# A change to a kernel

A Trainium2 kernel in Tile. Each change is traced through the code before it is run; then its result is given, and at the end why.

## The inputs

From the reference program:

~~~python
D_MODEL = 1024
BATCH = 1
SEQ = 512
DEPTH = 2
MEM_LEN = 256
BLOCK_Q = 128
H_A = 8
DH_A = 64
DC_A = 128
H_IDX = 8
DH_IDX = 64
TOPK_MAX = 256
H_SB = 8
DH_SB = 64
C_CONV = 512
CONV_W = 3
W_A = H_A * DH_A
W_SB = H_SB * DH_SB
W_BRANCH = 512
N_BRANCH = 3
H_X = 4
DH_X = 128
D_FF = 2816
N_BUCKETS = 32
MAX_DISTANCE = 128
DN_ALPHA = (2 * DEPTH) ** 0.25
DN_BETA = (8 * DEPTH) ** -0.25
LN_EPS = 1e-5
N_LN = 4
SPLITS = (W_A, DC_A, H_IDX * DH_IDX, DH_IDX, H_IDX, W_SB, W_SB, W_SB,
          C_CONV, C_CONV, C_CONV, D_MODEL, D_MODEL, D_MODEL)
P_TOTAL = sum(SPLITS)
kernel_name = "hybrid_dsa_stickbreak_shortconv_gated"
_drawn_inputs = setup_inputs
def setup_inputs(seed: int = 0) -> dict:
    key = jax.random.key(seed)
    ks = jax.random.split(key, 20)
    n = jax.random.normal
    f32 = jnp.float32
    return {
        "x": n(ks[0], (BATCH, SEQ, D_MODEL), f32),
        "mem": n(ks[1], (BATCH, MEM_LEN, D_MODEL), f32),
        "ln_g": 1.0 + 0.01 * n(ks[2], (DEPTH, N_LN, D_MODEL), f32),
        "ln_b": 0.01 * n(ks[3], (DEPTH, N_LN, D_MODEL), f32),
        "ffn_w_in": n(ks[4], (DEPTH, 2, D_MODEL, 2 * D_FF), f32) * D_MODEL ** -0.5,
        "ffn_w_out": n(ks[5], (DEPTH, 2, D_FF, D_MODEL), f32) * (D_FF ** -0.5 * DN_BETA),
        "w_mix_in": n(ks[6], (DEPTH, D_MODEL, P_TOTAL), f32) * D_MODEL ** -0.5,
        "b_gate": 0.01 * n(ks[7], (DEPTH, N_BRANCH, D_MODEL), f32),
        "kv_norm_g": 1.0 + 0.01 * n(ks[8], (DEPTH, DC_A), f32),
        "w_uk": n(ks[9], (DEPTH, H_A, DH_A, DC_A), f32) * DH_A ** -0.5,
        "w_uv": n(ks[10], (DEPTH, H_A, DC_A, DH_A), f32) * DC_A ** -0.5,
        "conv_w": n(ks[11], (DEPTH, CONV_W, C_CONV), f32) * CONV_W ** -0.5,
        "w_branch": n(ks[12], (DEPTH, N_BRANCH, W_BRANCH, D_MODEL), f32) * W_BRANCH ** -0.5,
        "w_mix_out": n(ks[13], (DEPTH, D_MODEL, D_MODEL), f32) * (D_MODEL ** -0.5 * DN_BETA),
        "xa_wq": n(ks[14], (DEPTH, D_MODEL, H_X * DH_X), f32) * D_MODEL ** -0.5,
        "xa_wkv": n(ks[15], (DEPTH, D_MODEL, 2 * H_X * DH_X), f32) * D_MODEL ** -0.5,
        "xa_wo": n(ks[16], (DEPTH, H_X * DH_X, D_MODEL), f32) * ((H_X * DH_X) ** -0.5 * DN_BETA),
        "rel_bias": 0.1 * n(ks[17], (N_BUCKETS, H_A), f32),
    }
def setup_inputs(seed=0):
    import zlib
    import numpy as np
    out = dict(_drawn_inputs(seed))
    spreads = {}
    factors = {'b_gate': 8.0, 'kv_norm_g': 8.0, 'rel_bias': 8.0}
    for name, (base, spread) in spreads.items():
        noise = np.random.default_rng([zlib.crc32(name.encode()), seed]).standard_normal(out[name].shape)
        drawn = base * np.exp(spread * noise) if base else spread * noise
        out[name] = __import__('jax').numpy.asarray(drawn.astype(out[name].dtype))
    for name, factor in factors.items():
        out[name] = (out[name] * factor).astype(out[name].dtype)
    return out
~~~

## The kernel

This version passes the check below.

~~~python
import math
from contextlib import ExitStack
import concourse.bass as bass
import concourse.tile as tile
from concourse import mybir
from concourse._compat import with_exitstack
F32 = mybir.dt.float32
F32R = mybir.dt.float32r
AF = mybir.ActivationFunctionType
OP = mybir.AluOpType
AX = mybir.AxisListType
DEPTH, S, D, M = 2, 512, 1024, 256
DFF = 2816
NJ = DFF // 128
NT = S // 128
KD = D // 128
H = 8
HX = 4
EPS = 1e-5
ALPHA = (2 * DEPTH) ** 0.25
IDX_SCALE = (8 ** -0.5) * (64 ** -0.5)
TOPK = 128
FAR = 1e30
LOW = 1e38
TAKEN = -3e38
CUT = -2e38
SKEW = 384
@with_exitstack
def trunk_kernel(ctx: ExitStack, tc: tile.TileContext, x_in, xt_in, mem_in, ln_g, ln_b, ffn_in, ffn_out,
                 mix_in, b_gate, kv_g, w_u, conv_w, branch, mix_out, xa_q, xa_k, xa_v, xa_o,
                 rel_bias, onehot, out):
    nc = tc.nc
    V, A, G, PE = nc.vector, nc.scalar, nc.gpsimd, nc.tensor
    consts = ctx.enter_context(tc.tile_pool(name="consts", bufs=1))
    big = ctx.enter_context(tc.tile_pool(name="big", bufs=1))
    wp = ctx.enter_context(tc.tile_pool(name="wp", bufs=1))
    ar = ctx.enter_context(tc.tile_pool(name="ar", bufs=1))
    small = ctx.enter_context(tc.tile_pool(name="small", bufs=8))
    psum = ctx.enter_context(tc.tile_pool(name="psum", bufs=1, space=bass.MemoryType.PSUM))
    dram = ctx.enter_context(tc.tile_pool(name="dram", bufs=1, space=bass.MemoryType.DRAM))
    NBUF = {"A": 28, "B": 14, "C": 8, "D": 4, "T": 4, "G": 3}
    NBANK = {"Z": 2, "O": 2, "X": 2, "P": 2}
    def sb(tag, dt=F32, shape=(128, 512)):
        return ar.tile(list(shape), dt, name=f"a{tag}", tag=tag, bufs=NBUF[tag])
    def pair(tag, shape=(128, 512)):
        return sb(tag, F32R, shape), sb(tag, F32R, shape)
    def bank(tag, shape=(128, 512)):
        return psum.tile(list(shape), F32, name=f"p{tag}", tag=tag, bufs=NBANK[tag])
    def sm(n=1, tag="s1"):
        return small.tile([128, n], F32, name=tag, tag=tag, bufs=8 if tag in ("mx", "sums", "m8") else 4)
    def f(ap):
        return ap.bitcast(F32)
    def mm3(o, lhs, rhs, start, stop, late_rhs=False):
        lh, ll = lhs
        rh, rl = rhs
        PE.matmul(o, lh, rh, start=start, stop=False)
        if late_rhs:
            PE.matmul(o, ll, rh, start=False, stop=False)
            PE.matmul(o, lh, rl, start=False, stop=stop)
        else:
            PE.matmul(o, lh, rl, start=False, stop=False)
            PE.matmul(o, ll, rh, start=False, stop=stop)
    def split(dst, src):
        h, l = dst
        A.copy(h, src)
        V.tensor_sub(l, src, f(h))
    def cut(hl, *idx):
        return tuple(t[idx] for t in hl)
    def wst(n=1024):
        return wp.tile([128, 1152], F32, name="wst", tag="wst", bufs=3)[:, :n]
    def load_unit(src):
        st = wst()
        nc.sync.dma_start(st, src)
        return st
    def unit_pieces(src, n):
        st = wst()
        hl = [wp.tile([128, 1024], F32R, name=t, tag=t, bufs=4) for t in ("wh", "wl")]
        for i in range(n):
            c = (slice(None), slice(i * 1024 // n, (i + 1) * 1024 // n))
            nc.sync.dma_start(st[c], src[c])
            split(cut(hl, *c), st[c])
            yield hl
    def unit(src, ahead=3000):
        with tc.high_priority(offset=ahead):
            st = load_unit(src)
            h = wp.tile([128, 1024], F32R, name="wh", tag="wh", bufs=4)
            l = wp.tile([128, 1024], F32R, name="wl", tag="wl", bufs=4)
            A.copy(h, st)
            V.tensor_sub(l, st, f(h))
        return h, l
    ident = consts.tile([128, 128], F32, name="ident")
    G.memset(ident, 0.0)
    G.affine_select(out=ident, in_=ident, pattern=[[-1, 128]], compare_op=OP.not_equal, fill=1.0,
                    base=0, channel_multiplier=1)
    lowmask = consts.tile([128, 128], F32, name="lowmask")
    G.memset(lowmask, 0.0)
    G.affine_select(out=lowmask, in_=lowmask, pattern=[[-1, 128]], compare_op=OP.is_ge, fill=LOW,
                    base=0, channel_multiplier=1)
    neghalf = consts.tile([128, 4], F32, name="neghalf")
    G.memset(neghalf, -0.5)
    bg = consts.tile([128, DEPTH, 3, KD], F32, name="bg")
    nc.gpsimd.dma_start(bg, b_gate)
    G.tensor_scalar(bg, bg, 0.5, None, op0=OP.mult)
    cw = consts.tile([128, DEPTH, 3, 4], F32, name="cw")
    nc.gpsimd.dma_start(cw, conv_w)
    kvg = consts.tile([128, DEPTH, 128], F32, name="kvg")
    nc.gpsimd.dma_start(kvg, bass.AP(tensor=kv_g.tensor, offset=kv_g.offset,
                                     ap=[[0, 128], [128, DEPTH], [1, 128]]))
    X = {}
    def load_x():
        for tb in range(NT):
            for hf in range(2):
                X[tb, hf] = sb("A")
                nc.scalar.dma_start(X[tb, hf], x_in[tb * 128:(tb + 1) * 128, hf * 512:(hf + 1) * 512])
    xT = {}
    def new_xT():
        xT["h"] = big.tile([128, KD, S], F32R, name="xTh", tag="xTh")
        xT["l"] = big.tile([128, KD, S], F32R, name="xTl", tag="xTl")
    xr = {}
    def build_xT(tb, tag="X", raw=False):
        for c2 in range(2):
            p = bank(tag, (128, 4, 128))
            for i in range(4):
                PE.transpose(p[:, i, :], X[tb, c2][:, i * 128:(i + 1) * 128], ident)
            s = (slice(None), slice(4 * c2, 4 * c2 + 4), slice(tb * 128, (tb + 1) * 128))
            split((xT["h"][s], xT["l"][s]), p)
            for kp in (2 * c2, 2 * c2 + 1) if raw else ():
                if tb % 2 == 0:
                    xr[tb // 2, kp] = sb("A", shape=(128, 2, 256))
                A.copy(xr[tb // 2, kp][:, :, tb % 2 * 128:tb % 2 * 128 + 128], p[:, kp % 2 * 2:kp % 2 * 2 + 2, :])
    def proj(ps, w, t0=0, n=S):
        for k in range(KD):
            mm3(ps[:, t0:t0 + n], cut(w, slice(None), slice(k * 128, (k + 1) * 128)),
                (xT["h"][:, k, t0:t0 + n], xT["l"][:, k, t0:t0 + n]), k == 0, k == KD - 1)
    def proj_first(blocks):
        for t0 in (0, 256):
            for ps, w in blocks:
                proj(ps, w, t0, 256)
    vdr = dram.tile([H, 128, SKEW], F32, name="vdr")
    vrow = dram.tile([H, SKEW], F32, name="vrow")
    def bias_rows():
        oh = sb("T")[:32, :SKEW]
        nc.gpsimd.dma_start(oh, onehot)
        ohr = sb("T", F32R)[:32, :SKEW]
        V.tensor_copy(ohr, oh)
        rb = sb("T")[:32, :128]
        G.memset(rb, 0.0)
        nc.gpsimd.dma_start(rb[:, :H], rel_bias)
        rbs = cut(pair("G"), slice(0, 32), slice(0, 128))
        split(rbs, rb)
        p = bank("X")
        for i in range(2):
            PE.matmul(p[:, :SKEW], rbs[i], ohr, start=i == 0, stop=i == 1)
        t = sb("T")
        A.copy(t[:H, :SKEW], p[:H, :SKEW])
        far = sm(1, "far")
        V.tensor_copy(far[:H], t[:H, 0:1])
        V.tensor_scalar(t[:H, :SKEW], t[:H, :SKEW], far[:H], -1.0, op0=OP.subtract, op1=OP.mult)
        nc.gpsimd.dma_start(vrow, t[:H, :SKEW])
        nc.gpsimd.dma_start(vdr, vrow[:, None, :].to_broadcast([H, 128, SKEW]))
    def ln_load(l, i):
        gb = []
        for src in (ln_g, ln_b):
            for hf in range(2):
                t = sb("T")
                nc.scalar.dma_start(t, bass.AP(tensor=src.tensor, offset=src.offset + (l * 4 + i) * D + hf * 512,
                                               ap=[[0, 128], [1, 512]]))
                gb.append(t)
        return gb
    def resid(tb, hf, ps, coef, st):
        V.scalar_tensor_tensor(X[tb, hf], ps, coef, X[tb, hf], op0=OP.mult, op1=OP.add)
        V.bn_stats(st[:, hf, :], X[tb, hf])
    def layer_norm(tb, st, gb, final, tag="X", raw=False):
        mv = sm(2, "mv")
        V.bn_aggr(mv, st)
        rs = sm(1, "rs")
        G.tensor_scalar(rs, mv[:, 1:2], EPS / (ALPHA * ALPHA), None, op0=OP.add)
        G.tensor_tensor(rs, rs, neghalf[:, :1], op=OP.pow)
        for hf in range(2):
            c = slice(hf * 512, (hf + 1) * 512)
            V.scalar_tensor_tensor(X[tb, hf], X[tb, hf], mv[:, 0:1], gb[hf], op0=OP.subtract, op1=OP.mult)
            V.scalar_tensor_tensor(X[tb, hf], X[tb, hf], rs, gb[2 + hf], op0=OP.mult, op1=OP.add)
            if final:
                nc.scalar.dma_start(out[tb * 128:(tb + 1) * 128, c], X[tb, hf])
        if not final:
            build_xT(tb, tag, raw)
    def out_blocks(lhs, src, coef, l, i):
        nu = len(lhs) // 2
        gb = ln_load(l, i)
        new_xT()
        ws = [[unit(src(hf, u)) for u in range(nu)] for hf in range(2)]
        for tb in range(NT):
            st = small.tile([128, 2, 6], F32, name="st", tag="st", bufs=6)
            for hf in range(2):
                acc = bank("PZOX"[tb])
                for j in range(2 * nu):
                    mm3(acc, cut(lhs[j], slice(None), slice(tb * 128, (tb + 1) * 128)),
                        cut(ws[hf][j // 2], slice(None), slice(j % 2 * 512, (j % 2 + 1) * 512)),
                        j == 0, j == 2 * nu - 1)
                resid(tb, hf, acc, coef, st)
            layer_norm(tb, st, gb, False, "XPOX"[tb], True)
    def out_product(n, lhs_of, src, coef, l, i, hold, final=False, raw=False):
        lhs = []
        nu = n // 2
        sts = [small.tile([128, 2, 6], F32, name="st", tag="st", bufs=6) for _ in range(NT)]
        def step(acc, tb, u, w):
            for i2 in range(2):
                j = 2 * u + i2
                mm3(acc, cut(lhs[j], slice(None), slice(tb * 128, (tb + 1) * 128)),
                    cut(w, slice(None), slice(i2 * 512, (i2 + 1) * 512)), j == 0, j == n - 1)
        for hf in range(2):
            if hf == 1:
                gb = ln_load(l, i)
            accs = [bank("ZZOO"[tb]) for tb in range(NT)]
            held = []
            for u in range(nu):
                w = unit(src(hf, u))
                if hf == 0:
                    lhs += [lhs_of(2 * u), lhs_of(2 * u + 1)]
                if hf == 1 and u >= nu - hold:
                    held.append((u, w))
                    continue
                for tb in range(NT):
                    step(accs[tb], tb, u, w)
            if hf == 1 and not final:
                new_xT()
            for tb in range(NT):
                for u, w in held:
                    step(accs[tb], tb, u, w)
                resid(tb, hf, accs[tb], coef, sts[tb])
                if hf == 1:
                    layer_norm(tb, sts[tb], gb, final, "PXXX"[tb], raw)
    def token_sums():
        T = [[pair("B" if i < 3 or kp == 0 else "C", (128, 2, 256)) for kp in range(2)] for i in range(4)]
        t = [[sb("A", shape=(128, 2, 256)) for _ in range(2)] for _ in range(4)]
        for i in range(4):
            for kp in range(2):
                x11, x12, x21, x22 = xr[0, kp], xr[1, kp], xr[0, 2 + kp], xr[1, 2 + kp]
                if i == 0:
                    V.tensor_sub(t[0][kp], x11, x12)
                elif i == 1:
                    V.scalar_tensor_tensor(t[1][kp], t[0][kp], -1.0, x22, op0=OP.mult, op1=OP.subtract)
                elif i == 2:
                    V.tensor_sub(t[2][kp], x22, x12)
                else:
                    V.scalar_tensor_tensor(t[3][kp], t[1][kp], -1.0, x21, op0=OP.mult, op1=OP.subtract)
                split(T[i][kp], t[i][kp])
        xr.clear()
        return T
    def weight_sums(src_a, src_b):
        with tc.high_priority(offset=3000):
            lo, hi = (slice(None), slice(0, 512)), (slice(None), slice(512, 1024))
            a = load_unit(src_a)
            b = load_unit(src_b)
            b1 = b[hi]
            wa, s12, s34 = ([wp.tile([128, 1024], F32R, name=t, tag=t, bufs=4) for t in ("wh", "wl")]
                            for _ in range(3))
            split(wa, a)
            s1, s3 = sb("T"), sb("T")
            V.tensor_add(s1, b[lo], b[hi])
            V.tensor_add(s3, a[lo], b[lo])
            s2, s4 = sb("T"), sb("T")
            V.tensor_add(s2, s1, a[lo])
            split(cut(s12, *hi), s2)
            split(cut(s12, *lo), s1)
            split(cut(s34, *lo), s3)
            V.tensor_add(s4, a[hi], s2)
            split(cut(s34, *hi), s4)
            w22 = pair("D")
            split(w22, b1)
        return {"11": cut(wa, *lo), "12": cut(wa, *hi), "22": w22, "s1": cut(s12, *lo), "s2": cut(s12, *hi),
                "s3": cut(s34, *lo), "s4": cut(s34, *hi)}
    def glu(j, pa, pb, gT):
        t = sb("G")
        A.activation(t, pa, AF.Silu)
        gT.append(sb("A" if j < 20 else "C"))
        V.tensor_mul(gT[j], pb, t)
    def ffn(l, k, final=False, pre=None):
        gT = []
        first = []
        for j in range(2):
            for ab in range(2):
                first.append((bank("PZ"[j]), pre.pop(0) if pre else unit(ffn_in[l, k, j, ab])))
        T = token_sums()
        proj_first(first)
        for j in range(2):
            glu(j, first[2 * j][0], first[2 * j + 1][0], gT)
        def plain(j, tag):
            ps = []
            for ab in range(2):
                w = unit(ffn_in[l, k, j, ab])
                ps.append(bank(tag))
                proj(ps[-1], w)
            glu(j, ps[0], ps[1], gT)
        def product(o, w, rhs):
            for kb in range(4):
                mm3(o, cut(w, slice(None), slice(kb * 128, kb * 128 + 128)), rhs(kb),
                    kb == 0, kb == 3)
        def quadrant(kh, th):
            return lambda kb: tuple(xT[c][:, 4 * kh + kb, th * 256:th * 256 + 256] for c in "hl")
        def token_sum(i):
            return lambda kb: cut(T[i][kb // 2], slice(None), kb % 2, slice(None))
        plain(2, "P")
        for j in range(3, NJ - 1):
            w = weight_sums(ffn_in[l, k, j, 0], ffn_in[l, k, j, 1])
            p1, p26, p57, p34 = (bank(t, (128, 2, 256)) for t in "PXZO")
            s, t1, t2, t3 = (sb(t, shape=(128, 2, 256)) for t in "CGCG")
            product(p1[:, 0, :], w["11"], quadrant(0, 0))
            A.copy(s[:, 0, :], p1[:, 0, :])
            product(p26[:, 1, :], w["s2"], token_sum(1))
            product(p26[:, 0, :], w["12"], quadrant(1, 0))
            V.tensor_add(t1, p26, s[:, 0:1, :].to_broadcast([128, 2, 256]))
            A.activation(t1[:, 0, :], t1[:, 0, :], AF.Silu)
            product(p57[:, 0, :], w["s1"], token_sum(0))
            product(p57[:, 1, :], w["s3"], token_sum(2))
            V.tensor_add(t2, p57, t1[:, 1:2, :].to_broadcast([128, 2, 256]))
            V.tensor_add(s[:, 1, :], p57[:, 0, :], t2[:, 1, :])
            product(p34[:, 0, :], w["s4"], quadrant(1, 1))
            product(p34[:, 1, :], w["22"], token_sum(3))
            V.tensor_add(t3, p34, t2)
            A.activation(t3[:, 0, :], t3[:, 0, :], AF.Silu)
            gT.append(sb("A" if j < 20 else "C"))
            V.scalar_tensor_tensor(gT[j][:, :256], t3[:, 1, :], -1.0, t1[:, 0, :], op0=OP.mult, op1=OP.mult)
            V.scalar_tensor_tensor(gT[j][:, 256:], s[:, 1, :], -1.0, t3[:, 0, :], op0=OP.mult, op1=OP.mult)
            if l == 0 and k == 0 and j == 6:
                load_x()
        plain(NJ - 1, "X")
        if l == 0 and k == 0:
            bias_rows()
        def parts(j):
            with tc.high_priority(offset=400):
                hl = pair("B" if j < 7 else "C" if j < 10 else "D" if j < 12 else "A")
                split(hl, gT[j])
            return hl
        out_product(NJ, parts, lambda hf, u: ffn_out[l, k, hf, u], 0.5 / ALPHA, l, 3 * k, 4, final,
                    k == 1 and not final)
    xsp = dram.tile([NT, 2, 128, 512], F32, name="xsp")
    def pack_q(tag, ps, t0=0, scale=None):
        out = []
        for hp in range(2):
            t = sb(tag, F32R)
            r, o = slice(hp * 64, hp * 64 + 64), slice(64 - hp * 64, 128 - hp * 64)
            if scale is None:
                A.copy(t[r, t0:], ps[r, t0:])
                V.tensor_sub(t[o, t0:], ps[r, t0:], f(t[r, t0:]))
            else:
                A.activation(t[r, t0:], ps[r, t0:], AF.Copy, scale=scale)
                V.scalar_tensor_tensor(t[o, t0:], ps[r, t0:], scale, f(t[r, t0:]), op0=OP.mult, op1=OP.subtract)
            out.append(t)
        return out
    def pack_k(pk):
        kd = [sb("B", F32R) for _ in range(2)]
        kl = []
        for hp in range(2):
            r = slice(hp * 64, hp * 64 + 64)
            for o in (hp, 1 - hp):
                A.copy(kd[hp][o * 64:o * 64 + 64, :], pk[r, :])
            kl.append(low_rows("B", pk, kd[hp], hp))
        return kd, kl
    def pack_v(pv):
        vr = sb("G")
        A.copy(vr, pv)
        pt = bank("X", (128, 4, 128))
        for b in range(4):
            PE.transpose(pt[:, b, :], vr[:, b * 128:(b + 1) * 128], ident)
        vt = []
        for hp in range(2):
            t = sb("B", F32R, (128, 4, 128))
            r, o = slice(hp * 64, hp * 64 + 64), slice(64 - hp * 64, 128 - hp * 64)
            A.copy(t[:, :, r], pt[:, :, r])
            V.tensor_sub(t[:, :, o], pt[:, :, r], f(t[:, :, r]))
            vt.append(t)
        return vt
    def head_values(vt, y, hp, P, tag):
        r, o = slice(hp * 64, hp * 64 + 64), slice(64 - hp * 64, 128 - hp * 64)
        po = bank("O")
        pT = transposed(P, 0)
        for kb in range(4):
            cur, pT = pT, transposed(P, kb + 1) if kb < 3 else None
            for i in range(2):
                PE.matmul(po[:, kb * 128:], vt[hp][:, kb, :], cur[i], start=kb == 0 and i == 0,
                          stop=kb == 3 and i == 1)
        t = sb(tag)
        A.copy(t[r, :], po[o, :])
        V.tensor_add(t[r, :], po[r, :], t[r, :])
        split(cut(y, r, slice(None)), t[r, :])
    def low_rows(tag, src, high, hp):
        t = sb(tag, F32R)
        r, o = slice(hp * 64, hp * 64 + 64), slice(64 - hp * 64, 128 - hp * 64)
        G.memset(f(t[o, :]), 0.0)
        V.tensor_sub(t[r, :], src[r, :], f(high[r, :]))
        return t
    def dot64(o, q, kd, kl, c0, W):
        PE.matmul(o, q[:, c0:c0 + 128], kd[:, :W], start=True, stop=False)
        PE.matmul(o, q[:, c0:c0 + 128], kl[:, :W], start=False, stop=True)
    def transposed(P, kb):
        n = (4 - kb) * 128
        pt = bank("X")
        for qb in range(kb, 4):
            PE.transpose(pt[:, (qb - kb) * 128:(qb - kb + 1) * 128], P[qb][:, kb * 128:(kb + 1) * 128], ident)
        pT = pair("D")
        split(cut(pT, slice(None), slice(0, n)), pt[:, :n])
        return cut(pT, slice(None), slice(0, n))
    def mixer(l):
        for tb in range(NT):
            for hf in range(2):
                nc.scalar.dma_start(xsp[tb, hf], X[tb, hf])
                del X[tb, hf]
        def block(i, t0=0):
            w = unit(mix_in[l, i])
            ps = bank("P")
            proj(ps, w, t0, S - t0)
            return ps
        first = [(bank(t), unit(mix_in[l, i])) for t, i in (("P", 0), ("P", 1), ("Z", 6), ("Z", 7))]
        proj_first(first)
        yc, ya, yb, acc = [], [], [], {}
        def conv_in(pcc, pch):
            c = sb("G")
            A.copy(c, pcc)
            z = small.tile([128, S + 4], F32, name="zc", tag="zc", bufs=1)
            G.memset(z[:, :2], 0.0)
            V.tensor_mul(z[:, 2:S + 2], pch, c)
            return z
        def conv(j):
            z = z0 if j == 0 else conv_in(block(6 + 3 * j), block(7 + 3 * j))
            y = sb("G")
            A.activation(y, z[:, 2:S + 2], AF.Copy, scale=cw[:, l, 2, j:j + 1])
            V.scalar_tensor_tensor(y, z[:, 1:S + 1], cw[:, l, 1, j:j + 1], y, op0=OP.mult, op1=OP.add)
            V.scalar_tensor_tensor(y, z[:, 0:S], cw[:, l, 0, j:j + 1], y, op0=OP.mult, op1=OP.add)
            pcb = block(8 + 3 * j)
            V.tensor_mul(y, pcb, y)
            yc.append(pair("A"))
            split(yc[j], y)
        z0 = conv_in(first[2][0], first[3][0])
        raw = sb("T")
        A.copy(raw, first[0][0])
        pt = bank("X", (128, 4, 128))
        for b in range(4):
            PE.transpose(pt[:, b, :], raw[:, b * 128:(b + 1) * 128], ident)
        cn = sb("T", shape=(128, 4, 128))
        ss = sm(4, "ss")
        for b in range(4):
            A.activation(cn[:, b, :], pt[:, b, :], AF.Square, accum_out=ss[:, b:b + 1])
        rk = sm(4, "rk")
        G.tensor_scalar(rk, ss, 1.0 / 128, EPS, op0=OP.mult, op1=OP.add)
        G.tensor_tensor(rk, rk, neghalf, op=OP.pow)
        for b in range(4):
            V.scalar_tensor_tensor(cn[:, b, :], pt[:, b, :], rk[:, b:b + 1], kvg[:, l, :], op0=OP.mult,
                                   op1=OP.mult)
        pt = bank("X")
        for b in range(4):
            PE.transpose(pt[:, b * 128:(b + 1) * 128], cn[:, b, :], ident)
        ckT = pair("A")
        split(ckT, pt)
        pik = first[1][0]
        raw = sb("T")
        A.copy(raw, pik)
        ikd, ikl = pair("D")
        for o in (0, 64):
            s = (slice(o, o + 64), slice(None))
            A.copy(ikd[s], pik[0:64, :])
            V.tensor_sub(ikl[s], pik[0:64, :], f(ikd[s]))
        pt = bank("X", (128, 4, 128))
        for b in range(4):
            PE.transpose(pt[:, b, :], raw[:, b * 128:(b + 1) * 128], ident)
        iw = small.tile([128, 4, 8], F32, name="iw", tag="iw", bufs=2)
        A.activation(iw, pt[:, :, 64:72], AF.Copy, scale=IDX_SCALE)
        scores = wst(1152)
        sc = {1: scores[:, 0:256], 2: scores[:, 256:640], 3: scores[:, 640:1152]}
        for p in range(4):
            iq = pack_q("B", block(2 + p, 128), 128)
            for hp in range(2):
                h = 2 * p + hp
                for qb in (1, 2, 3):
                    W = (qb + 1) * 128
                    z = bank("Z")
                    dot64(z[:, :W], iq[hp], ikd, ikl, qb * 128, W)
                    r = sb("T")
                    A.activation(r[:, :W], z[:, :W], AF.Relu)
                    wcol = iw[:, qb, h:h + 1]
                    if h == 0:
                        V.tensor_scalar(sc[qb][:, :W], r[:, :W], wcol, None, op0=OP.mult)
                    else:
                        V.scalar_tensor_tensor(sc[qb][:, :W], r[:, :W], wcol, sc[qb][:, :W],
                                               op0=OP.mult, op1=OP.add)
        for qb in (1, 2, 3):
            d = slice(qb * 128, (qb + 1) * 128)
            V.tensor_sub(sc[qb][:, d], sc[qb][:, d], lowmask)
        def topk_rounds(r0, r1):
            for r in range(r0, r1):
                for qb in (1, 2, 3):
                    W = (qb + 1) * 128
                    m8 = sm(8, "m8")
                    V.max(m8, sc[qb][:, :W])
                    V.match_replace(out=sc[qb][:, :W], in_to_replace=m8, in_values=sc[qb][:, :W],
                                    imm_value=TAKEN)
                    if r == TOPK // 8 - 1:
                        V.tensor_scalar(sc[qb][:, :W], sc[qb][:, :W], CUT, FAR, op0=OP.is_gt, op1=OP.mult)
        def sb_proj(p):
            q = pack_q("B", block(18 + 3 * p))
            kd, kl = pack_k(block(19 + 3 * p))
            vt = pack_v(block(20 + 3 * p))
            yb.append(pair("A"))
            return q, kd, kl, vt
        def sb_weights(pr, hp):
            q, kd, kl, vt = pr
            P = []
            for qb in range(4):
                W = (qb + 1) * 128
                d = slice(qb * 128, W)
                z = bank("Z")
                dot64(z[:, :W], q[hp], kd[hp], kl[hp], qb * 128, W)
                m = sb("T")
                A.activation(m[:, :W], z[:, :W], AF.Sigmoid, scale=-0.125)
                s = sb("C")
                A.activation(s[:, :W], z[:, :W], AF.Sigmoid, scale=0.125)
                for t, fill in ((m, 1.0), (s, 0.0)):
                    G.affine_select(out=t[:, d], in_=t[:, d], pattern=[[-1, 128]], compare_op=OP.is_gt,
                                    fill=fill, base=0, channel_multiplier=1)
                mr = m[:, :W][:, ::-1]
                V.tensor_tensor_scan(mr, mr, mr, 1.0, op0=OP.mult, op1=OP.bypass)
                ins = V.tensor_mul(s[:, :W - 1], s[:, :W - 1], m[:, 1:W])
                P.append(s)
            return P, ins
        def open_gate(b, j, tag="G"):
            pg = block(34 + 8 * b + j)
            g = sb(tag)
            A.activation(g, pg, AF.Tanh, scale=0.5, bias=bg[:, l, b, j:j + 1])
            return g
        def gate(b, j, ys, w, i, g=None):
            g = g or open_gate(b, j)
            pb = bank("P")
            for k in range(4):
                mm3(pb, cut(w, slice(None), slice(i * 512 + k * 128, i * 512 + (k + 1) * 128)), ys[k],
                    k == 0, k == 3)
            if j in acc:
                V.scalar_tensor_tensor(g, g, 1.0, pb, op0=OP.add, op1=OP.mult)
                V.tensor_add(acc[j], acc[j], g)
            else:
                acc[j] = sb("A")
                V.scalar_tensor_tensor(acc[j], g, 1.0, pb, op0=OP.add, op1=OP.mult)
        def gates(b, jp, ys, early={}):
            w = unit(branch[l, jp, b])
            for i in range(2):
                gate(b, 2 * jp + i, ys, w, i, early.get(2 * jp + i))
        pend = None
        for st in range(8):
            p, hp = divmod(st, 2)
            if hp == 0:
                pr = sb_proj(p)
            P, ins = sb_weights(pr, hp)
            if st < 4:
                conv(st)
            else:
                gates(2, st - 4, yc)
            if pend:
                head_values(*pend)
            pend = (pr[3], yb[p], hp, P, "T")
            with tc.issue_after(ins.ins):
                topk_rounds(2 * st, 2 * st + 2)
        head_values(*pend)
        w_st = load_unit(w_u[l])
        pt = bank("X")
        for p in range(4):
            PE.transpose(pt[:, p * 128:(p + 1) * 128], w_st[:, p * 128:(p + 1) * 128], ident)
        wuk, wuv = pair("B"), pair("A")
        split(wuk, pt)
        split(wuv, w_st[:, 512:])
        def expand(w, p):
            ps = bank("Z")
            mm3(ps, cut(w, slice(None), slice(p * 128, (p + 1) * 128)), ckT, True, True)
            return ps
        def dsa_proj(p):
            q = pack_q("B", block(30 + p), 0, -0.125)
            kd, kl = pack_k(expand(wuk, p))
            return q, kd, kl, pack_v(expand(wuv, p))
        def dsa_weights(pr, p, hp):
            h = 2 * p + hp
            q, kd, kl, vt = pr
            toep = small.tile([128, 256], F32, name="toep", tag="toep", bufs=2)
            nc.scalar.dma_start(toep, bass.AP(tensor=vdr.tensor, offset=vdr.offset + h * 128 * SKEW + 128,
                                              ap=[[SKEW - 1, 128], [1, 256]]))
            P = []
            for qb in range(4):
                W = (qb + 1) * 128
                z = bank("Z")
                dot64(z[:, :W], q[hp], kd[hp], kl[hp], qb * 128, W)
                n0 = max(W - 256, 0)
                V.tensor_add(z[:, n0:W], z[:, n0:W], toep[:, 256 - (W - n0):])
                e = sb("C")
                mx = sm(1, "mx")
                V.tensor_tensor_reduce(out=e[:, :W], in0=z[:, :W], in1=sc[qb][:, :W] if qb else lowmask,
                                       scale=1.0, scalar=3e38, op0=OP.add, op1=OP.min, accum_out=mx)
                sums = sm(1, "sums")
                A.activation(e[:, :W], e[:, :W], AF.Exp, scale=-1.0, bias=mx, accum_out=sums)
                V.reciprocal(sums, sums)
                V.tensor_scalar(e[:, :W], e[:, :W], sums, None, op0=OP.mult)
                P.append(e)
            return P
        pend = None
        for st in range(8):
            p, hp = divmod(st, 2)
            if hp == 0:
                pr = dsa_proj(p)
                ya.append(pair("A"))
            P = dsa_weights(pr, p, hp)
            if hp == 0:
                gw = unit(branch[l, p, 1])
            gate(1, st, yb, gw, hp)
            if pend:
                head_values(*pend)
            pend = (pr[3], ya[p], hp, P, "D")
        early = {j: open_gate(0, j, "T") for j in range(4)}
        mT = memory_load()
        head_values(*pend)
        kT = memory_keys(l, mT)
        mg = []
        for jp in range(4):
            gates(0, jp, ya, early)
            for j in (2 * jp, 2 * jp + 1):
                mg.append(pair("B" if j < 7 else "C"))
                split(mg[j], acc[j])
        for tb in range(NT):
            for hf in range(2):
                X[tb, hf] = sb("A")
                nc.scalar.dma_start(X[tb, hf], xsp[tb, hf])
        out_product(len(mg), mg.__getitem__, lambda hf, u: mix_out[l, hf, u], 0.5 / ALPHA, l, 1, 4)
        return kT, mT
    def memory_load():
        mT = [pair("A", (128, 2, M)) for _ in range(4)]
        for i in range(4):
            t = sb("C", shape=(128, 2, M))
            nc.scalar.dma_start(t, mem_in[i])
            split(mT[i], t)
        return mT
    def memory_keys(l, mT):
        kT = [pair("A", (128, 2, M)) for _ in range(2)]
        for h in range(HX):
            w = unit(xa_k[l, h])
            ps = bank("Z")
            for k in range(KD):
                mm3(ps[:, :M], cut(w, slice(None), slice(k * 128, (k + 1) * 128)),
                    cut(mT[k // 2], slice(None), k % 2, slice(None)), k == 0, k == KD - 1)
            split(cut(kT[h // 2], slice(None), h % 2, slice(None)), ps[:, :M])
        return kT
    def memory_values(l, mT, between):
        vs = [pair("A") for _ in range(2)]
        ps = [bank("P") for _ in range(2)]
        ws = [unit(xa_v[l, u]) for u in range(4)]
        for mb in range(2):
            for k in range(KD):
                mm3(ps[mb], cut(mT[k // 2], slice(None), k % 2, slice(mb * 128, (mb + 1) * 128)),
                    cut(ws[k // 2], slice(None), slice(k % 2 * 512, (k % 2 + 1) * 512)), k == 0, k == KD - 1)
            split(vs[mb], ps[mb])
            between(mb)
        return vs
    def cross(l, kT, mT):
        scale = 128 ** -0.5
        first = [(bank("P" if h < 2 else "Z"), unit(xa_q[l, h])) for h in range(HX)]
        q = [pair("B") for _ in range(HX)]
        oT = []
        def queries(t):
            c = (slice(None), slice(t * 256, t * 256 + 256))
            for h in range(HX):
                proj(*first[h], t * 256, 256)
            for h in range(HX):
                split(cut(q[h], *c), first[h][0][c])
        def weights(t, h):
            e = sb("C", shape=(128, 2, M))
            z = bank("O", (128, 2, M))
            for i in range(2):
                qb = 2 * t + i
                mm3(z[:, i, :], cut(q[h], slice(None), slice(qb * 128, (qb + 1) * 128)),
                    cut(kT[h // 2], slice(None), h % 2, slice(None)), True, True)
            mx = sm(2, "mx")
            V.tensor_reduce(mx, z, axis=AX.X, op=OP.max)
            V.tensor_scalar(mx, mx, -scale, None, op0=OP.mult)
            sums = sm(2, "sums")
            for i in range(2):
                A.activation(e[:, i, :], z[:, i, :], AF.Exp, scale=scale, bias=mx[:, i:i + 1],
                             accum_out=sums[:, i:i + 1])
            V.reciprocal(sums, sums)
            for i in range(2):
                V.tensor_scalar(e[:, i, :], e[:, i, :], sums[:, i:i + 1], None, op0=OP.mult)
            return e
        def turned(e):
            pt = bank("X", (128, 2, 256))
            for mb in range(2):
                for i in range(2):
                    PE.transpose(pt[:, mb, i * 128:(i + 1) * 128], e[:, i, mb * 128:(mb + 1) * 128], ident)
            pT = pair("D", (128, 2, 256))
            split(pT, pt)
            return pT
        def values(t, h, pT):
            o = bank("O")
            for mb in range(2):
                mm3(o[:, :256], cut(vs[mb], slice(None), slice(h * 128, (h + 1) * 128)),
                    cut(pT, slice(None), mb, slice(None)), mb == 0, mb == 1, True)
            split(cut(oT[h], slice(None), slice(t * 256, t * 256 + 256)), o[:, :256])
        queries(0)
        e = {(0, h): weights(0, h) for h in range(HX)}
        queries(1)
        e.update({(1, h): weights(1, h) for h in range(HX)})
        order = [(t, h) for t in range(2) for h in range(HX)]
        pT = {}
        def turn(n):
            if n < len(order):
                pT[n] = turned(e[order[n]])
        vs = memory_values(l, mT, lambda mb: turn(mb))
        oT += [pair("A") for _ in range(HX)]
        for n, (t, h) in enumerate(order):
            values(t, h, pT[n])
            turn(n + 2)
        out_blocks(oT, lambda hf, u: xa_o[l, hf, u], 1.0 / ALPHA, l, 2)
    new_xT()
    with tc.high_priority(offset=8000):
        head = unit_pieces(ffn_in[0, 0, 0, 0], 2)
        for n in range(8):
            if n in (0, 2):
                w0 = next(head)
            t = xr[n // 4, n % 4] = sb("A", shape=(128, 2, 256))
            nc.sync.dma_start(t, xt_in[n // 4, n % 4])
            s = (slice(None), slice(2 * (n % 4), 2 * (n % 4) + 2), slice(n // 4 * 256, n // 4 * 256 + 256))
            split((xT["h"][s], xT["l"][s]), t)
            if n == 3:
                w1 = unit(ffn_in[0, 0, 0, 1], 0)
    pre = [w0, w1]
    for l in range(DEPTH):
        ffn(l, 0, pre=pre)
        cross(l, *mixer(l))
        ffn(l, 1, final=l == DEPTH - 1)
def _layout(inp):
    import numpy as np
    a = {k: np.asarray(v) for k, v in inp.items()}
    L = DEPTH
    c = np.ascontiguousarray
    def cols(w):
        n = w.shape[-1] // 128
        return w.reshape(L, KD, 128, n, 128).transpose(0, 3, 2, 1, 4).reshape(L, n, 128, 1024)
    def rows(w):
        n = w.shape[1] // 256
        return w.reshape(L, n, 2, 128, 2, 512).transpose(0, 4, 1, 3, 2, 5).reshape(L, 2, n, 128, 1024)
    w = a["ffn_w_in"].reshape(L, 2, KD, 128, 2, NJ, 128)
    ffn_in = w.transpose(0, 1, 5, 4, 3, 2, 6).reshape(L, 2, NJ, 2, 128, 1024)
    ffn_out = a["ffn_w_out"].reshape(L, 2, NJ // 2, 2, 128, 2, 512).transpose(0, 1, 5, 2, 4, 3, 6)
    ffn_out = ffn_out.reshape(L, 2, 2, NJ // 2, 128, 1024)
    o = np.cumsum([0, 512, 128, 512, 64, 8, 512, 512, 512, 512, 512, 512, 1024, 1024, 1024])
    qa, ckv, iq, ik, iw, qs, ks, vs, cb, cc, ch, ga, gb, gc = [
        a["w_mix_in"][:, :, o[i]:o[i + 1]] for i in range(14)]
    def b(t, j):
        return t[:, :, j * 128:(j + 1) * 128]
    pad = np.zeros((L, D, 56), np.float32)
    parts = [ckv, ik, iw, pad, iq]
    parts += [b(t, j) for j in range(4) for t in (cc, ch, cb)]
    parts += [b(t, j) for j in range(4) for t in (qs, ks, vs)]
    parts += [qa, ga, gb, gc]
    mix_in = cols(np.concatenate(parts, axis=-1))
    br = a["w_branch"].reshape(L, 3, 4, 128, 4, 2, 128).transpose(0, 4, 1, 3, 5, 2, 6)
    br = br.reshape(L, 4, 3, 128, 1024)
    wuk = a["w_uk"].reshape(L, 4, 128, 128).transpose(0, 2, 1, 3).reshape(L, 128, 512)
    wuv = a["w_uv"].transpose(0, 2, 1, 3).reshape(L, 128, 512)
    xk, xv = a["xa_wkv"][:, :, :512], a["xa_wkv"][:, :, 512:]
    xv = xv.reshape(L, 4, 2, 128, 512).transpose(0, 1, 3, 2, 4).reshape(L, 4, 128, 1024)
    idx = 256 - np.arange(SKEW)
    n = np.maximum(idx, 0)
    nf = np.maximum(n, 1).astype(np.float32)
    large = 16 + (np.log(nf / np.float32(16)) / np.float32(math.log(8.0)) * np.float32(16)).astype(np.int32)
    bucket = np.where(n < 16, n, np.minimum(large, 31))
    onehot = ((np.arange(32)[:, None] == bucket[None, :]) & (idx >= 0)[None, :]).astype(np.float32)
    return {k: c(v) for k, v in {
        "x": a["x"].reshape(S, D), "xt": a["x"].reshape(2, 256, 4, 2, 128).transpose(0, 2, 4, 3, 1),
        "mem": a["mem"].reshape(M, 4, 2, 128).transpose(1, 3, 2, 0), "ln_g": a["ln_g"], "ln_b": a["ln_b"],
        "ffn_in": ffn_in, "ffn_out": ffn_out, "mix_in": mix_in,
        "b_gate": a["b_gate"].reshape(L, 3, KD, 128).transpose(3, 0, 1, 2),
        "kv_g": a["kv_norm_g"], "w_u": np.concatenate([wuk, wuv], axis=-1),
        "conv_w": a["conv_w"].reshape(L, 3, 4, 128).transpose(3, 0, 1, 2),
        "branch": br, "mix_out": rows(a["w_mix_out"]), "xa_q": cols(a["xa_wq"]), "xa_k": cols(xk),
        "xa_v": xv, "xa_o": rows(a["xa_wo"]), "rel_bias": a["rel_bias"], "onehot": onehot}.items()}
def kernel(**inputs):
    import concourse.bacc as _bacc
    import concourse.tile as _tile
    from concourse import mybir as _mybir
    from concourse.bass_utils import run_bass_kernel_spmd as _run
    nc = _bacc.Bacc("TRN2", target_bir_lowering=False, num_devices=1)
    arrays, args = {}, []
    for name, v in _layout(inputs).items():
        arrays[f"in_{name}"] = v
        args.append(nc.dram_tensor(f"in_{name}", v.shape, _mybir.dt.from_np(v.dtype), kind="ExternalInput").ap())
    args.append(nc.dram_tensor("out_x", (S, D), F32, kind="ExternalOutput").ap())
    with _tile.TileContext(nc, schedule_with_timeline_sim=True) as tc:
        trunk_kernel(tc, *args)
    r = _run(nc, [arrays], core_ids=[0])
    return r.results[0]["out_x"].reshape(1, S, D)
~~~

## The check

Each version is built for the chip and then run in the instruction-level simulator with its race detector on. The run must end, and the outputs must be finite and agree with the reference within bounds. A version can fail by a data race, a semaphore race, a deadlock, NaN or inf, wrong values, a read of memory that it has not written, or a refusal by the build. The simulator fills memory that was never written with NaN and refuses most reads of bytes that still belong to an earlier tile. Tile gives a tile its slot at its first write; tiles of one tag take their slots in the order in which the code first writes them, while other ready work may be reordered; a deadlock over slots is found when the kernel is built.

## Change 1, to the kernel above

~~~diff
--- before.py
+++ after.py
@@ -38,7 +38,7 @@
     small = ctx.enter_context(tc.tile_pool(name="small", bufs=8))
     psum = ctx.enter_context(tc.tile_pool(name="psum", bufs=1, space=bass.MemoryType.PSUM))
     dram = ctx.enter_context(tc.tile_pool(name="dram", bufs=1, space=bass.MemoryType.DRAM))
-    NBUF = {"A": 28, "B": 14, "C": 8, "D": 4, "T": 4, "G": 3}
+    NBUF = {"A": 28, "B": 12, "C": 8, "D": 6, "T": 4, "G": 3}
     NBANK = {"Z": 2, "O": 2, "X": 2, "P": 2}
     def sb(tag, dt=F32, shape=(128, 512)):
         return ar.tile(list(shape), dt, name=f"a{tag}", tag=tag, bufs=NBUF[tag])
@@ -231,7 +231,7 @@
                 if hf == 1:
                     layer_norm(tb, sts[tb], gb, final, "PXXX"[tb], raw)
     def token_sums():
-        T = [[pair("B" if i < 3 or kp == 0 else "C", (128, 2, 256)) for kp in range(2)] for i in range(4)]
+        T = [[pair("B" if i < 3 else "CD"[kp], (128, 2, 256)) for kp in range(2)] for i in range(4)]
         t = [[sb("A", shape=(128, 2, 256)) for _ in range(2)] for _ in range(4)]
         for i in range(4):
             for kp in range(2):
@@ -329,7 +329,7 @@
             bias_rows()
         def parts(j):
             with tc.high_priority(offset=400):
-                hl = pair("B" if j < 7 else "C" if j < 10 else "D" if j < 12 else "A")
+                hl = pair("B" if j < 6 else "C" if j < 9 else "D" if j < 12 else "A")
                 split(hl, gT[j])
             return hl
         out_product(NJ, parts, lambda hf, u: ffn_out[l, k, hf, u], 0.5 / ALPHA, l, 3 * k, 4, final,
@@ -371,14 +371,12 @@
             V.tensor_sub(t[:, :, o], pt[:, :, r], f(t[:, :, r]))
             vt.append(t)
         return vt
-    def head_values(vt, y, hp, P, tag):
+    def head_values(vt, y, hp, pT, tag):
         r, o = slice(hp * 64, hp * 64 + 64), slice(64 - hp * 64, 128 - hp * 64)
         po = bank("O")
-        pT = transposed(P, 0)
         for kb in range(4):
-            cur, pT = pT, transposed(P, kb + 1) if kb < 3 else None
             for i in range(2):
-                PE.matmul(po[:, kb * 128:], vt[hp][:, kb, :], cur[i], start=kb == 0 and i == 0,
+                PE.matmul(po[:, kb * 128:], vt[hp][:, kb, :], pT[kb][i], start=kb == 0 and i == 0,
                           stop=kb == 3 and i == 1)
         t = sb(tag)
         A.copy(t[r, :], po[o, :])
@@ -393,14 +391,21 @@
     def dot64(o, q, kd, kl, c0, W):
         PE.matmul(o, q[:, c0:c0 + 128], kd[:, :W], start=True, stop=False)
         PE.matmul(o, q[:, c0:c0 + 128], kl[:, :W], start=False, stop=True)
-    def transposed(P, kb):
-        n = (4 - kb) * 128
-        pt = bank("X")
-        for qb in range(kb, 4):
-            PE.transpose(pt[:, (qb - kb) * 128:(qb - kb + 1) * 128], P[qb][:, kb * 128:(kb + 1) * 128], ident)
-        pT = pair("D")
-        split(cut(pT, slice(None), slice(0, n)), pt[:, :n])
-        return cut(pT, slice(None), slice(0, n))
+    def transposed(P):
+        out = {}
+        for group in ((0,), (1, 3), (2,)):
+            pt = bank("X")
+            n = 0
+            for kb in group:
+                out[kb] = slice(n, n + (4 - kb) * 128)
+                for qb in range(kb, 4):
+                    PE.transpose(pt[:, n:n + 128], P[qb][:, kb * 128:(kb + 1) * 128], ident)
+                    n += 128
+            pT = pair("D")
+            split(cut(pT, slice(None), slice(0, n)), pt[:, :n])
+            for kb in group:
+                out[kb] = cut(pT, slice(None), out[kb])
+        return out
     def mixer(l):
         for tb in range(NT):
             for hf in range(2):
@@ -549,16 +554,16 @@
             if hp == 0:
                 pr = sb_proj(p)
             P, ins = sb_weights(pr, hp)
+            pT = transposed(pend[3]) if pend else None
             if st < 4:
                 conv(st)
             else:
                 gates(2, st - 4, yc)
             if pend:
-                head_values(*pend)
+                head_values(*pend[:3], pT, pend[4])
             pend = (pr[3], yb[p], hp, P, "T")
             with tc.issue_after(ins.ins):
                 topk_rounds(2 * st, 2 * st + 2)
-        head_values(*pend)
         w_st = load_unit(w_u[l])
         pt = bank("X")
         for p in range(4):
@@ -597,28 +602,33 @@
                 V.tensor_scalar(e[:, :W], e[:, :W], sums, None, op0=OP.mult)
                 P.append(e)
             return P
-        pend = None
         for st in range(8):
             p, hp = divmod(st, 2)
+            if st == 0:
+                pT = transposed(pend[3])
             if hp == 0:
                 pr = dsa_proj(p)
                 ya.append(pair("A"))
+            if st == 0:
+                head_values(*pend[:3], pT, pend[4])
             P = dsa_weights(pr, p, hp)
+            pT = transposed(pend[3]) if st else None
             if hp == 0:
                 gw = unit(branch[l, p, 1])
             gate(1, st, yb, gw, hp)
-            if pend:
-                head_values(*pend)
-            pend = (pr[3], ya[p], hp, P, "D")
+            if st:
+                head_values(*pend[:3], pT, pend[4])
+            pend = (pr[3], ya[p], hp, P, "G")
+        pT = transposed(pend[3])
         early = {j: open_gate(0, j, "T") for j in range(4)}
         mT = memory_load()
-        head_values(*pend)
+        head_values(*pend[:3], pT, pend[4])
         kT = memory_keys(l, mT)
         mg = []
         for jp in range(4):
             gates(0, jp, ya, early)
             for j in (2 * jp, 2 * jp + 1):
-                mg.append(pair("B" if j < 7 else "C"))
+                mg.append(pair("B" if j < 6 else "C"))
                 split(mg[j], acc[j])
         for tb in range(NT):
             for hf in range(2):
~~~

### Trace

1. The diff, hunk by hunk.
 - `NBUF`: B goes 14 to 12, D goes 4 to 6.
 - `token_sums`: `T[3][0]` moves from B to C, and `T[3][1]` from C to D.
 - `parts`: B for j<6, C for 6..8, D for 9..11, A from 12.
 - `head_values` takes ready `pT` and reads `pT[kb][i]`.
 - `transposed(P)` makes three X banks and three D pairs for groups (0), (1,3), (2).
 - The stick-breaking loop transposes before `conv`/`gates`, and its trailing `head_values` is gone.
 - The DSA loop finishes that pending head at st 0, and its own heads use tag G.
 - `mg`: B for j<6, C for 6 and 7.

2. Space. The arena holds 28+14+8+4+4+3 = 61 slots before and 28+12+8+6+4+3 = 61 after, all of `(128, 512)` 4-byte size. No growth.

3. `token_sums`. i<3 gives six pairs, so 12 B tiles, exactly 12. C holds `T[3][0]` (2), `s` and `t2` (2 per j), and `gT[20]`, `gT[21]` (2). That is 6 of 8 with one j live. D holds `T[3][1]` (2) plus `w22`, leaving 4 slots, two generations, as many as before. Could a prefetched `w22` take D before `T[3][1]`? First writes within a tag keep code order, and `T = token_sums()` precedes every `weight_sums`. The readers index `T[i][kb // 2]`, independent of tag. Closed.

4. `parts`. j=0..5 uses 12 B. j=6..8 uses 6 C, and with `gT[20]`, `gT[21]` that is 8 of 8. j=9..11 uses 6 D of 6. j=12..21 uses 20 A, the same count as before. Do the T tiles and `w22` block this? Their last readers are the products of j=20, before `plain(NJ - 1, "X")` and before `out_product`; no later instruction has to run first. A is unaffected: X 8 plus 20 gT is 28, and each split frees a gT.

5. `transposed` by hand.
 - Group (0,): n runs 0..512, `out[0]` = 0:512.
 - Group (1, 3): kb=1 takes qb 1,2,3, columns 0:384; kb=3 takes qb 3, columns 384:512. Total 512 fp32, one 2 KiB bank.
 - Group (2,): qb 2,3, columns 0:256.

 `split(... slice(0, n))` writes every column later read, and each transposed PSUM column is written before it. `cut` turns each slice into a pair. The moving widths are 512, 384, 256, 128, against `po[:, kb * 128:]` widths 512, 384, 256, 128. The operands keep type F32R. Each `P[qb]` is read at kb ≤ qb, inside its written width W.

6. Do several transposes in one bank disturb each other? The Trainium skill's PSUM page says clearing acts on bits, not data, and nothing accumulates here. The accumulating group in `po` is in an O bank, started once with kb=0, i=0 over all 512 columns, in the same kb order as before. Closed.

7. D slots in the mixer. `ikd, ikl = pair("D")` is last read by the indexer's `dot64`, before the first `transposed` at st 1. Each `transposed` needs 6 D, all of them, so the previous head's matmuls must be done. In the stick-breaking loop, the st 1 head is multiplied before the st 2 transpose, and so on to st 7. Then the DSA st 0 transpose comes after the st 7 `head_values`. The DSA st 1 transpose comes after the st 0 `head_values`. The final transpose comes after st 7's. At no point are two generations required together. Would the output temporary need a seventh D? It is now `"G"`, or `"T"` for stick-breaking heads, so no.

8. B slots. One stick-breaking p writes q 2, kd 2, kl 2, vt 2 = 8. At the next p, only the earlier `vt[1]` remains: 9 of 12. Before DSA, `wuk` takes 2. At DSA st 0: wuk 2, pending stick-breaking `vt[1]` 1, new 8 = 11 of 12. Must anything else be live? Stick-breaking q, kd, kl of p=3 end with the `dot64` of `sb_weights` at st 7, already earlier. At DSA st 2, 4 and 6: at most wuk 2, old `vt[1]` 1, new 8 = 11. The old vt is read by `head_values` after the projection, and no thirteenth B tile is requested before it. This is satisfied.

9. `mg` asks for 12 B. `wuk` ended with `expand` at p=3, and the last vt with the trailing `head_values`, which comes earlier. `mg[6]`, `mg[7]` use 4 C; memory-load staging in C is released after its split. The later `cross` asks for 8 B, 8 C for `e`, and at most 4 D in `turned`, since `turn(n + 2)` follows `values(n)`.

10. C during the loops. P is 4 tiles, and the next P is 4: 8 of 8. The earlier P is released by `transposed`, called right after the weights. At DSA st 0 the pending P is transposed even before the new weights. After the loop, `transposed(pend[3])` precedes `memory_load`'s C tiles.

11. T and G. `early` holds 4 T of 4 across the last `head_values`, whose temporary is G. G at that place has no long-lived tile: `g` ends in `gate`, `vr` ends in its transposes. At DSA st 0 the temporary is T, before `early` exists, with T free once top-k staging and masks are consumed. Closed.

12. A. `yb[3]` already got its slots at st 7 when the hp 0 half was written. DSA peak: acc 8, yb 8, ya 8, ckT 2, wuv 2 = 28, the full tag. Then mT is written after the last yb reader `gate(1, 7)`: acc 8, ya 8, mT 8 = 24, and kT makes 28.

13. Data order. Is `yb[3]` complete before the first DSA gate reads `ys[3]`? `if st == 0: head_values(...)` stands before `gate(1, st, yb, gw, hp)`, and writes the hp 1 rows. `ya[3]`'s second half is written by the trailing call, before `gates(0, jp, ya, early)`. `pend[:3]` is (vt, y, hp), and index 4 is the tag. When `pr` is replaced at hp 0, `pend[0]` still names the old vt. At stick-breaking st 0, `pT` is None and no head is computed.

14. PSUM. `transposed` requests three X tiles over two banks; the third waits for the first's split, whose D slots come free as in step 7. P, Z and O use is unchanged in count. No new engine meets PSUM; the splits are ScalarE and VectorE, each with one PSUM input.

15. Weighing. The riskiest place is B at DSA st 0, 11 of 12; it is closed by the last `dot64` readers of p=3 preceding `dsa_proj(0)`. D at exactly 6 is closed by each `head_values` preceding the next `transposed`. No wrong index or unwritten column was found, so the forecast is a pass, with residual doubt in the scheduler under full tags.

Verdict before the run: it passes the check (chance of passing: 88 in 100).

### Result

The version passed the check. It also gave the right result on a Trainium2 chip.

## Why change 1 passed

A near version deadlocked:

~~~text
DeadlockException: Deadlock detected!
Tile zc_18225 (needed by I-18226, InstMemset from kernel.py::426) is waiting for a slot of tag 'zc' (without tag= or offset=, a tile's tag is its name) of pool 'small' (bufs=1); all of that tag's slots are held by zc_17505.
Tile toep_20388 (needed by I-20389, InstDMACopy from kernel.py::586) is waiting for a slot of tag 'toep' (without tag= or offset=, a tile's tag is its name) of pool 'small' (bufs=2); all of that tag's slots are held by toep_20083, toep_20183.
Tile aT_9581 (needed by I-9582, InstDMACopy from kernel.py::166) is waiting for a slot of tag 'T' of pool 'ar' (bufs=4); all of that tag's slots are held by aT_8733, aT_8735, aT_8737, aT_8739.
[cut]
~~~

From that version to this one:

~~~diff
--- before.py
+++ after.py
@@ -629,5 +629,5 @@
             gates(0, jp, ya, early)
             for j in (2 * jp, 2 * jp + 1):
-                mg.append(pair("B" if j < 7 else "C"))
+                mg.append(pair("B" if j < 6 else "C"))
                 split(mg[j], acc[j])
         for tb in range(NT):
~~~

Tag "B" was cut from 14 slots to 12, so every place that filled it to 14 had to shrink with it.

The easiest to miss is the merged gate output. Each `pair` takes two tiles, and `mg.append(pair("B" if j < 6 else "C"))` asks for 6 × 2 = 12 B tiles and 2 × 2 = 4 C tiles. None can be given up early: `out_product(len(mg), mg.__getitem__, ...)` keeps each pair in `lhs` and reads it for `hf` 0 and again for `hf` 1.

With `j < 7` the loop asks for 14. `mg[6]` waits for a slot held by `mg[0]` to `mg[5]`. Their last readers are the `hf` 1 products, whose accumulators need the Z and O banks of the `hf` 0 accumulations, and each of those also needs `mg[6]`. That is a cycle.

The two versions differ in this line alone, so it causes the deadlock. The printed message names only waits on `zc`, `toep` and tag "T" before the cut. Those are likely work stalled around the block; that the cut part names a B tile is likely, not shown.

The rule, that a tile waits for a slot of its tag and a slot cycle is found at build, comes from the check's text and the message.

`parts` shrank likewise (`j < 6`, `j < 9`, `j < 12`). The head pipeline fits within 12 B and fits 6 D exactly.

The trace in hindsight. Step 9 decided it: "`mg` asks for 12 B", with the former holders of B gone first. It did not say why 12 is a hard ceiling, namely that all pairs stay live to the end of `out_product`; step 8's B count was called the riskiest place instead. Step 4 did the same count for `parts`.

Step 11 is false in "T free once top-k staging and masks are consumed": the top-k scores lie in `wst(1152)`, `m8` in pool `small` and `lowmask` in `consts`. Tag T there holds `m` from `sb_weights`, released by its `tensor_mul`, so the conclusion stands.

Step 12 overcounts in "DSA peak: acc 8, yb 8, ya 8, ckT 2, wuv 2 = 28": `ckT` and `wuv` are last read by `dsa_proj(3)` at st 6, while `ya[3]` is first written at st 7, so at st 6 the count is 8 + 8 + 6 + 2 + 2 = 26. Tag A is full only once `kT` is written, as the step's last count says, so the conclusion stands.

The result settles the doubt about exactly full tags B, C, D and A, both for the build and, by the reported chip run, for the values.

To carry over. When slots are moved between tags, recount every user of the shrunk tag, especially lists such as `mg` whose tiles all stay live until a later two-pass product has read them.
